# A change to a kernel

A Trainium2 kernel in raw Bass. Each change is traced through the code before it is run; then its result is given, and at the end why.

## The inputs

From the reference program:

~~~python
D_MODEL = 1024
BATCH = 1
SEQ = 512
DEPTH = 2
BRANCH_W = D_MODEL // 2
N_BRANCHES = 3
POOL_WINDOWS = (2, 4, 8, 16)
POOL_GROUPS = 4
POOL_GROUP_W = BRANCH_W // POOL_GROUPS
RET_HEADS = 4
RET_HEAD_DIM = BRANCH_W // RET_HEADS
RET_CHUNK = 128
ROPE_BASE = 10000.0
RWKV_HEAD_DIM = 64
RWKV_HEADS = BRANCH_W // RWKV_HEAD_DIM
RWKV_W_LORA = 64
RWKV_A_LORA = 64
RWKV_SHIFT_W = 3 * BRANCH_W + RWKV_W_LORA + RWKV_A_LORA
IN_SPLIT_SIZES = (BRANCH_W, BRANCH_W, BRANCH_W, BRANCH_W, BRANCH_W, BRANCH_W,
                  RWKV_SHIFT_W, BRANCH_W, N_BRANCHES * D_MODEL)
D_IN = sum(IN_SPLIT_SIZES)
NORM_EPS = 1e-6
RET_NORM_EPS = 1e-5
RWKV_NORM_EPS = 64e-5
DEPTH_2 = 1
HEAD_DIM = 64
N_HEADS_DIL = 8
N_HEADS_FOX = 8
D_DIL = N_HEADS_DIL * HEAD_DIM
D_FOX = N_HEADS_FOX * HEAD_DIM
D_MIX = D_DIL + D_FOX
D_IN_2 = 3 * D_DIL + 3 * D_FOX + N_HEADS_FOX
DILATED_BRANCHES = ((128, 1), (512, 4), (2048, 16))
SEG = 128
BLOCK_Q = 128
N_BUCKETS = 32
MAX_DISTANCE = 2048
def setup_inputs(seed=0):
    out = dict(first_inputs(seed))
    for name, value in second_inputs(seed + 1).items():
        if name != "x":
            out[name + "_2"] = value
    return out
def setup_inputs(seed=0):
    import zlib
    import numpy as np
    out = dict(_drawn_inputs(seed))
    spreads = {}
    factors = {'ret_norm_g': 3.015,
     'rwkv_w2': 4.266,
     'rwkv_a0': 3.454,
     'rwkv_ln_w': 3.297,
     'rwkv_ln_b': 8.0,
     'out_norm_dil_2': 3.667,
     'out_norm_fox_2': 2.961,
     'ffn_norm_2': 3.028,
     'b_router_group_2': 4.818,
     'b_router_expert_2': 8.0,
     'final_norm_2': 2.722}
    for name, (base, spread) in spreads.items():
        noise = np.random.default_rng([zlib.crc32(name.encode()), seed]).standard_normal(out[name].shape)
        drawn = base * np.exp(spread * noise) if base else spread * noise
        out[name] = __import__('jax').numpy.asarray(drawn.astype(out[name].dtype))
    for name, factor in factors.items():
        out[name] = (out[name] * factor).astype(out[name].dtype)
    return out
~~~

## The kernel

This version passes the check below. Parts that the changes do not touch are left out, as marked.

~~~python
import math
from contextlib import ExitStack
import numpy as np
import concourse.bass as bass
from concourse import mybir
F32 = mybir.dt.float32
FR = mybir.dt.float32r
I32 = mybir.dt.int32
ALU = mybir.AluOpType
ACT = mybir.ActivationFunctionType
AX_X = mybir.AxisListType.X
P = 128
T = 512
NT = T // P
D = 1024
KD = D // P
W = 512
CW = W // P
LAYERS = 2
RET_H, RET_D = 4, 128
RW_H, RW_D = 8, 64
WINDOWS = (2, 4, 8, 16)
RMS_EPS = 1e-6
# ... lines 24 to 32 left out
HD = 64
# ... lines 34 to 41 left out
SLOT = 80
# ... lines 43 to 46 left out
CHUNK = KD * P
RING = 3
FIRST, LAYER_B = {}, 0
# ... lines 50 to 55 left out
ATT_B = 6 * CW + KD
# ... lines 57 to 72 left out
_names = [("mean", P), ("ones", P), ("freq", 64), ("eps", 1), ("ident", P), ("blk64", P), ("gram", W), ("lvl", NL * P),
          ("ret_mask", W), ("ret_q", W), ("ret_k", 4), ("inv_count", 64), ("off", 2), ("causal", P),
          ("iota", SLOT), ("rev", EXPERTS), ("ids", TOP_K * NT), ("tiers", TIERS), ("more", TILES)]
CCOL, NCONST = {}, 0
# ... lines 77 to 83 stand in the diff
    out = np.zeros((P, NCONST), np.float32)
    def put(name, a):
        out[:, CCOL[name][0]:CCOL[name][1]] = a
    put("ident", np.eye(P))
    put("blk64", row // RW_D == col // RW_D)
    put("mean", np.full((P, P), 1.0 / D))
    put("ones", np.ones((P, P)))
# ... lines 91 to 94 left out
    scale = RET_D ** -0.5
# ... lines 96 to 123 left out
def program(nc, ada, wstream, lparams, gparams, consts, distances, experts, last_norm, x_in, pos_in, out):
    with ExitStack() as ctx:
        one_pass = {}
        def sb(name, shape, dt=F32, split=False):
            tensor = ctx.enter_context(nc.sbuf_tensor(name, shape, dt))
            if split:
                one_pass[name] = nc.alloc_sbuf_tensor_at(name + "_r", shape, FR, offset=nc.sbuf_base - 4 * math.prod(shape[1:]))
            return tensor
        def r(a):
            return bass.AP(tensor=one_pass[a.tensor.name], offset=a.offset, ap=a.ap)
        SEM, PER, given = {}, {}, {}
# ... lines 135 to 138 left out
        def inc(ins, name, by=1):
            given[name] = given.get(name, 0) + by
            ins.then_inc(SEM[name], by)
        wmem = sb("wmem", [P, 2 * RING, CHUNK], split=True)
        xT = sb("xT", [P, KD, T], split=True)
        hT = sb("hT", [P, KD, T], split=True)
        h_hi = sb("h_hi", [P, KD, T], split=True)
        lpar = sb("lpar", [P, NPAR])
        gpar = sb("gpar", [P, NGLOB])
        cst = sb("cst", [P, NCONST])
        slots = sb("slots", [P, 9, CW, T], split=True)
        br_pool = sb("br_pool", [P, CW, T], split=True)
        gm_mem = sb("gm_mem", [P, 4096], split=True)
        ztp = sb("ztp", [P, 3, 8, P], split=True)
        wu_sb = sb("wu_sb", [P, 2 * T])
# ... lines 154 to 159 stand in the diff
        c_act = sb("c_act", [P, KD])
        posi = sb("posi", [P, NT], I32)
        posf = sb("posf", [P, NT])
        cosT = sb("cosT", [P, NT, 64])
        sinT = sb("sinT", [P, NT, 64])
        hsum = sb("hsum", [P, 32])
        hvar = sb("hvar", [P, 32])
# ... lines 167 to 179 left out
        banks = ctx.enter_context(nc.psum_tensor("banks", [P, 8, T], F32))
# ... lines 181 to 183 left out
        def glob(name, c=None):
            a, b = GCOL[name]
            return gpar[:, a:b] if c is None else gpar[:, a + c:a + c + 1]
        def con(name, c=None):
# ... lines 188 to 193 stand in the diff
        zt, tt, pt = ztp[:, 0], ztp[:, 1], ztp[:, 2]
# ... lines 195 to 222 left out
        def job(name, drained, k):
            jobs.append((name, drained, k))
# ... lines 225 to 246 left out
        for i, what in enumerate("vbk"):
# ... lines 248 to 272 left out
        for i, what in enumerate("qkv"):
# ... lines 274 to 302 left out
                job(f"ada{cp}", "mods_step", cp)
# ... lines 304 to 309 stand in the diff
        chunk_used = [full_of(f"r{c}") for c in range(CW)] + [full_of("wl")]
# ... lines 311 to 319 left out
        assert len(chunk_used) == LAYER_B
        split_count = lambda b: b + 1 - sum(w <= b for w in WHOLE)
        for s in range(RING):
            sem(f"wload{s}", 16 * LAYER_B // RING)
# ... lines 324 to 330 stand in the diff
        sem("rope_arg")
        sem("rope_ready")
        LAYER_SEMS = []
        for name, per in (("bank_full", NJ), ("params_loaded", 16), ("x_done", 8), ("adaload0", 16 * ADA_B // 2), ("adaload1", 16 * ADA_B // 2),
                          ("ada_step", KD * ADA_B), ("mods_step", 4), ("omm_ready", 2), ("xsq_ready", 8), ("xsq_summed", 7),
                          ("rms_ready", 1), ("rms_sqrt", 1),
                          ("h_scaled", 8), ("h_ready", 8), ("mix_scaled", 13), ("mixed", 13), ("wl_tanh", 1),
# ... lines 338 to 356 left out
        def landed(engine, b, base=0):
            engine.wait_ge(SEM[f"wload{b % RING}"], base + 16 * (b // RING + 1))
# ... lines 359 to 368 left out
        def setup_sync(sp):
# ... lines 370 to 375 left out
            sp.dma_start(cst[:, 0:EARLY_CONST], consts[:, 0:EARLY_CONST]).then_inc(SEM["const_loaded"], 16)
            sp.dma_start(posi[:, :], pos_in).then_inc(SEM["pos_loaded"], 16)
            sp.dma_start(xT[:, :, :].rearrange("p k t -> p (k t)"), x_in).then_inc(SEM["x_loaded"], 16)
# ... lines 379 to 385 left out
            sp.dma_start(cst[:, EARLY_CONST:NCONST], consts[:, EARLY_CONST:NCONST]).then_inc(SEM["const_rest"], 16)
        def setup_tensor(pe):
# ... lines 388 to 393 left out
            def sums(i):
                b = BY_DVE[i]
                pe.wait_ge(SEM["first_step"], FIRST_STEPS * (i + 1))
# ... lines 397 to 403 left out
            for k in range(KD):
                pe.wait_ge(SEM["first_sq"], k + 1)
                mm = nc.tensor.matmul(banks[:, 1], con("mean"), hT[:, k, :], start=(k == 0), stop=(k == KD - 1))
# ... lines 407 to 412 stand in the diff
            for j in range(2):
                nc.tensor.matmul(banks[0:DIL_H, 2 + j, 0:HALF_ROW], gpar[0:BUCKETS + 1, a:a + DIL_H],
# ... lines 415 to 420 stand in the diff
            act.wait_ge(SEM["glob_loaded"], 16)
            nc.scalar.activation(c_act[:, :], glob("c"), ACT.Silu).then_inc(SEM["c_ready"], 1)
            act.wait_ge(SEM["x_loaded"], 16)
            for k in range(KD):
                nc.scalar.activation(hT[:, k, :], xT[:, k, :], ACT.Square).then_inc(SEM["first_sq"], 1)
# ... lines 426 to 431 stand in the diff
                    .then_inc(SEM["dr_drained"], 1)
# ... lines 433 to 438 left out
        def setup_vector(dve):
            v = nc.vector
            def rotary_angles():
# ... lines 442 to 462 left out
                rope(v.scalar_tensor_tensor(ang, turns, -1.0, turns, ALU.mult, ALU.max))
# ... lines 464 to 473 stand in the diff
                    w_k, c_k, acc = ada_first[:, b, k * 256:(k + 1) * 256], c_act[:, k:k + 1], acc_first[i][k % 2]
                    if k < 2:
                        ins = v.tensor_scalar(acc, w_k, c_k, None, ALU.mult)
                    else:
                        dve.wait_ge(SEM["first_step"], at + k - 1)
                        ins = v.scalar_tensor_tensor(acc, w_k, c_k, acc, ALU.mult, ALU.add)
                    ins.then_inc(SEM["first_step"], 1)
                dve.wait_ge(SEM["first_step"], at + KD)
                v.tensor_tensor(acc_first[i][0], acc_first[i][0], acc_first[i][1], ALU.add).then_inc(SEM["first_step"], 1)
            dve.wait_ge(SEM["glob_loaded"], 16)
            dve.wait_ge(SEM["ada_summed"], 1)
            mods = mods_mem[:, 0]
            v.tensor_tensor(mods[:, 8:24], banks[:, 0, 0:16], glob("b_first"), ALU.add).then_inc(SEM["first_mods"], 1)
            dve.wait_ge(SEM["first_mods"], 1)
            v.scalar_tensor_tensor(mods[:, 24:32], mods[:, 16:24], 1.0, glob("norm_first"), ALU.add, ALU.mult).then_inc(SEM["first_mods"], 1)
        def layer_sync(sp, L):
            def after(name, k):
                sp.wait_ge(SEM[name], L * PER[name] + k)
# ... lines 492 to 539 left out
        def layer_tensor(pe, L):
            state_ = {"job": 0}
            def after(name, k=None):
                pe.wait_ge(SEM[name], L * PER[name] + (PER[name] if k is None else k))
            def open_bank(name):
                j = state_["job"]
                assert jobs[j][0] == name, (name, jobs[j])
                if j >= 8 or L > 0:
                    drained, k = jobs[j - 8][1:]
                    after(drained, k if j >= 8 else k - PER[drained])
                state_["job"] = j + 1
                return banks[:, (L * NJ + j) % 8]
            def full(mm):
                inc(mm, "bank_full")
# ... lines 554 to 568 left out
            def project_tok(prefix, parts=range(2)):
                for b in parts:
                    o = [open_bank(f"{prefix}{b}{tp}") for tp in range(2)]
                    for half in range(2):
# ... lines 573 to 575 left out
                        for n in range(NT):
                            cols = slice(n % 2 * 256, n % 2 * 256 + 256)
# ... lines 578 to 591 left out
            if L == 0:
                pe.wait_ge(SEM["first_mods"], 2)
# ... lines 594 to 621 left out
            if L == 0:
                pe.wait_ge(SEM["const_rest"], 16)
# ... lines 624 to 626 left out
                full(nc.tensor.matmul(o, con("blk64"), X1[:, c, :], start=True, stop=True))
# ... lines 628 to 632 left out
                full(nc.tensor.matmul(o, con("blk64"), X3[:, c, :], start=True, stop=True))
# ... lines 634 to 660 left out
            for n in range(NT):
# ... lines 662 to 720 left out
                for h in range(RW_H):
                    cols = slice(h * 64, h * 64 + 64)
# ... lines 723 to 730 left out
                if n < NT - 1:
                    o_s = open_bank(f"s{n}")
                    for c in range(CW):
                        cols = slice(c * P, c * P + P)
# ... lines 735 to 737 left out
                for h in range(RW_H):
                    cols = slice(h * 64, h * 64 + 64)
# ... lines 740 to 742 left out
                if n < NT - 1:
                    for c in range(CW):
                        cols = slice(c * P, c * P + P)
# ... lines 746 to 768 left out
            for n in range(NT):
# ... lines 770 to 778 left out
                for h in range(RET_H):
                    cols = slice(h * P, h * P + P)
# ... lines 781 to 786 left out
                if n < NT - 1:
                    o = open_bank(f"kv{n}")
                    for h in range(RET_H):
                        cols = slice(h * P, h * P + P)
# ... lines 791 to 796 left out
            for cp in range(KD // 2):
# ... lines 798 to 815 left out
                if cp > 0:
# ... lines 817 to 819 left out
                        mm = nc.tensor.matmul(o[:, j:j + 1], ada_acc[j // 2][:, j % 2 * P:j % 2 * P + P], con("ones")[:, 0:1],
                                              start=True, stop=True)
                    full(mm)
            for c in range(KD):
                w, o = weights(FIRST["wo"] + c), open_bank(f"wo{c}")
                for k in range(KD):
                    if c == 0:
                        after("m_split", k + 1)
                    for i, (lhs, rhs) in enumerate(((w[0], m_hi[k]), (w[0], mT[:, k, :]), (w[1], m_hi[k]))):
# ... lines 829 to 838 stand in the diff
            def bank(name):
                after("bank_full", JOB[name] + 1)
                return banks[:, (L * NJ + JOB[name]) % 8]
            shift = mods_mem[:, L % 2, 8:16]
            def high(b, l=L):
                if b >= LAYER_B:
                    b, l = b - LAYER_B, L + 1
                if l == LAYERS:
                    w = landed(act, b, 16 * LAYERS * LAYER_B // RING)
                    nc.scalar.activation(r(chunk(b)[0]), w, ACT.Copy).then_inc(SEM["a_high"], 1)
                elif b not in WHOLE:
                    w = landed(act, b, l * PER[f"wload{b % RING}"])
                    inc(nc.scalar.activation(r(chunk(b)[0]), w, ACT.Copy), "w_high")
# ... lines 852 to 885 left out
            for c in range(CW):
                inc(nc.scalar.activation(pool_gate[:, c, :], bank(f"pg{c}"), ACT.Silu), "pg_ready")
                high(FIRST["pg"] + c + RING)
                if c == 1:
                    if L == 0:
                        act.wait_ge(SEM["const_rest"], 16)
# ... lines 892 to 963 left out
            for cp in range(KD // 2):
# ... lines 965 to 983 left out
                for i in range(3):
                    if i == 2 and cp == KD // 2 - 1:
                        merged_high(KD - 2)
                        merged_high(KD - 1)
# ... lines 988 to 998 stand in the diff
                dve.wait_ge(SEM[name], L * PER[name] + (PER[name] if k is None else k))
            def bank(name):
                after("bank_full", JOB[name] + 1)
                return banks[:, (L * NJ + JOB[name]) % 8]
            done = {}
            def step(ins, name):
                inc(ins, name)
                done[name] = done.get(name, 0) + 1
                after(name, done[name])
            now, mods = mods_mem[:, L % 2], mods_mem[:, (L + 1) % 2]
# ... lines 1009 to 1020 stand in the diff
                inc(v.scalar_tensor_tensor(r(hT[:, k, :]), hT[:, k, :], now[:, 8 + k:9 + k], r(h_hi[:, k, :]), ALU.add, ALU.subtract),
# ... lines 1022 to 1062 left out
                    last = v.tensor_tensor_scan(X2[:, c, t0:t0 + P], con("ones"), G_[:, c, t0:t0 + P], 0.0,
                                                ALU.mult, ALU.add)
# ... lines 1065 to 1076 left out
            if L == 0:
                dve.wait_ge(SEM["const_rest"], 16)
# ... lines 1079 to 1131 left out
                        last = v.scalar_tensor_tensor(state[:, c, :], state[:, c, :], e_end[:, c, n:n + 1], con("blk64"),
                                                      ALU.mult, ALU.mult)
                    inc(last, "s_ready")
                    after("s_ready", n + 1)
            def head_norm(z, squares, heads, width, eps, name, sqrt_name):
                z3 = z.rearrange("p n (h d) -> p (n h) d", d=width)
                q3 = squares.rearrange("p n (h d) -> p (n h) d", d=width)
                mean, var = hsum[:, 0:heads], hvar[:, 0:heads]
# ... lines 1140 to 1170 left out
            for h in range(RET_H):
                cols = slice(h * P, h * P + P)
# ... lines 1173 to 1245 left out
            def add_square(k):
                after("xsq_ready", k + 1)
                step(v.tensor_tensor(hT[:, 0, :], hT[:, 0, :], hT[:, k, :], ALU.add), "xsq_summed")
            after("x_back")
            for c in range(KD):
                inc(v.scalar_tensor_tensor(xT[:, c, :], bank(f"wo{c}"), mods[:, c:c + 1], xT[:, c, :],
                                           ALU.mult, ALU.add), "x_done")
# ... lines 1253 to 1260 stand in the diff
                pool.wait_ge(SEM[name], L * PER[name] + k)
            count = [0]
            def low(first, end):
                for b in range(first, end):
                    if b not in WHOLE:
                        after("w_high", split_count(b))
                        hi, lo = chunk(b)
                        inc(g.tensor_tensor(r(lo), lo, r(hi), ALU.subtract), "w_split")
            def step(ins):
                inc(ins, "pool_step")
                count[0] += 1
                after("pool_step", count[0])
# ... lines 1273 to 1278 left out
            if L == 0:
                pool.wait_ge(SEM["const_rest"], 16)
# ... lines 1281 to 1298 left out
            for n in range(NT):
# ... lines 1300 to 1306 left out
                if n > 0:
                    after("z_init", SUBS * (n + 1))
# ... lines 1309 to 1315 stand in the diff
        with nc.Block() as block:
            @block.sync
            def _(sp):
                setup_sync(sp)
                for L in range(LAYERS):
# ... lines 1321 to 1337 left out
            def _(pool):
                for L in range(LAYERS):
                    layer_gpsimd(pool, L)
        numbers = [SEM[name].num for name in LAYER_SEMS]
        assert numbers == list(range(numbers[0], numbers[-1] + 1))
        nc.sync.sem_clear(range(numbers[0], numbers[-1] + 1))
        nc.all_engine_barrier()
        layer_ctx.close()
# ... lines 1346 to 1351 stand in the diff
        pairs = [(kind, tb, h) for kind in range(2) for tb in range(NT) for h in range(0, DIL_H, 2)]
        PER_GRP = DIL_H // 2
        assert len(jobs) % 2 == 0
# ... lines 1355 to 1366 left out
        for what, done in (("hk", "h_tok"), ("xk", "x_tok")):
# ... lines 1368 to 1371 left out
        JOB = {name: j for j, (name, _, _) in enumerate(jobs)}
# ... lines 1373 to 1376 left out
        for kind in range(2):
            chunk_used += [full_of(f"{w}{c}") for w in (("qd", "kd"), ("qf", "kf"))[kind] for c in range(CW)]
            for b in range(2):
                chunk_used += [("half_read", 2 * kind + b + 1), full_of(f"v{'df'[kind]}{2 * b + 1}")]
        chunk_used += [full_of(f"ao{c}") for c in range(KD)]
# ... lines 1382 to 1388 stand in the diff
                     "f_high", "f_split", "hn_high", "hn_split", "oT_split"):
            sem(name)
        qd, kd, vd, qf, kf, vf = SL[:6]
# ... lines 1392 to 1398 left out
        squares_mem = slots[:, 6:8].rearrange("p s c t -> p (s c) t")
# ... lines 1400 to 1507 left out
        with nc.Block() as block:
            @block.sync
            def _(sp):
                def load_chunk(b):
                    name, count = chunk_used[b - RING]
                    sp.wait_ge(SEM[name], count)
                    sp.dma_start(wmem[:, b % RING], wstream[LAYERS * LAYER_B + b]).then_inc(SEM[f"wload{b % RING}"], 16)
                sp.dma_start(dil_rows.rearrange("h (p y) -> h p y", y=DIL_ROW),
                             dil_once.unsqueeze(1).broadcast_to([DIL_H, P, DIL_ROW])).then_inc(SEM["dr_spread"], 16)
                for b in range(RING, OUT + RING):
# ... lines 1518 to 1523 left out
                    if b == CW + DIL_H + 1:
                        sp.wait_ge(SEM["negc_step"], 4)
                        sp.dma_start(negc_once, f_sb).then_inc(SEM["negc_stored"], 16)
                        sp.wait_ge(SEM["negc_stored"], 16)
                        sp.dma_start(gm_mem[:, :], negc_once.rearrange("h t -> (h t)").unsqueeze(0).broadcast_to([P, FOX_H * T])) \
                          .then_inc(SEM["negc_loaded"], 16)
# ... lines 1530 to 1534 left out
                sp.wait_ge(SEM["att_full"], JOB[f"ot{KD - 1}"] + 1)
# ... lines 1536 to 1564 left out
            def _(pe):
                at = [0]
                def after(name, k):
                    pe.wait_ge(SEM[name], k)
                def open_bank(name):
                    j = at[0]
                    assert att_jobs[j][0] == name, (name, att_jobs[j])
                    if j >= RB:
                        after(*att_jobs[j - RB][1:])
                    at[0] = j + 1
                    return banks[:, j % RB]
                def full(mm):
                    mm.then_inc(SEM["att_full"], 1)
# ... lines 1578 to 1580 left out
                def feature_job(name, b, x, fresh=False):
                    w, o = [part.rearrange("p (k n) -> p k n", k=KD) for part in weights(b)], open_bank(name)
                    for k in range(KD):
                        if fresh:
                            after("oT_split", k + 1)
                        for i, (lhs, rhs) in enumerate(products(w, x)):
# ... lines 1587 to 1597 stand in the diff
                for j in range(2):
                    for k in range(KD):
# ... lines 1600 to 1603 left out
                for j in range(2):
                    for k in range(KD):
                        if j == 0:
                            after("hn_split", k + 1)
# ... lines 1608 to 1613 stand in the diff
                        continue
                    for b in range(2):
                        o = [open_bank(f"{what}{2 * b + tp}") for tp in range(2)]
                        for half in range(2):
                            w = [part.rearrange("p (k n) -> p k n", k=KD // 2) for part in weights(CW * i + 2 * b + half)]
                            for n in range(NT):
                                cols = slice(n % 2 * 256, n % 2 * 256 + 256)
# ... lines 1621 to 1656 left out
                def values(i):
# ... lines 1658 to 1664 left out
                    for e in range(2):
                        cols = slice((h + e) * HD, (h + e) * HD + HD)
# ... lines 1667 to 1698 left out
                    mm = nc.tensor.matmul(banks[:, COUNT_BANK, n:n + 1], squares_2[0][:, n * P:n * P + P], con("mean")[:, 0:1],
                                          start=True, stop=True)
# ... lines 1701 to 1731 left out
                def gate_up(e, half):
                    g, j = 2 * e + half, BLK["ab"[half], e]
                    if g < SPLIT_FROM:
# ... lines 1735 to 1737 left out
                        for kk in range(KD // 2):
                            cols = slice((4 * half + kk) * SLOT, (4 * half + kk + 1) * SLOT)
# ... lines 1740 to 1749 left out
                    for kk in range(KD // 2):
                        cols = slice((4 * half + kk) * SLOT, (4 * half + kk + 1) * SLOT)
# ... lines 1752 to 1800 left out
            def _(act):
                def after(name, k):
                    act.wait_ge(SEM[name], k)
# ... lines 1804 to 1823 stand in the diff
                nc.scalar.activation(f_tmp, f_tmp, ACT.Ln, bias=1.0).then_inc(SEM["f_act"], 1)
                for i, (z, what) in enumerate(((qd, "qd"), (kd, "kd"), (vd, "vd"), (qf, "qf"), (kf, "kf"), (vf, "vf"))):
                    for c in range(CW):
                        if what[0] == "v" and c % 2 == 0:
                            high(CW * i + c + RING)
                        o = bank(f"{what}{c}")
                        dst = z[:, c, :]
                        if what[0] == "v":
                            o = o.rearrange("p (n f) -> p n f", n=2)
                            dst = z[:, 2 * (c % 2):2 * (c % 2) + 2, (c // 2) * 256:(c // 2) * 256 + 256]
# ... lines 1834 to 1839 stand in the diff
                        after("o_sq", group)
                    nc.scalar.activation(u_sb[:, :], o_tok[group // NT][:, group % NT, :], ACT.Square,
# ... lines 1842 to 1863 left out
                nc.scalar.activation(hvar[:, 0:8], hvar[:, 0:8], ACT.Sqrt).then_inc(SEM["o_root"], 1)
# ... lines 1865 to 1870 left out
                for c in range(KD):
                    o = bank(f"ot{c}")
                    nc.scalar.activation(r(h_hi[:, c, :]), o, ACT.Copy, scale=glob("out_norm", c))
                    nc.scalar.activation(oT[:, c, :], o, ACT.Copy, scale=glob("out_norm", c)).then_inc(SEM["oT_ready"], 1)
                for c in range(KD):
                    after("x_att", c + 1)
                    nc.scalar.activation(squares_2[c], xT[:, c, :], ACT.Square).then_inc(SEM["n_sq"], 1)
                    nc.scalar.activation(h_gain[:, c, :], xT[:, c, :], ACT.Copy, scale=glob("ffn_norm", c)).then_inc(SEM["h_gained"], 1)
                    high(OUT + c + RING)
                after("sums_ready", 1)
                nc.scalar.activation(rstd_tok, banks[:, COUNT_BANK, 0:NT], ACT.Sqrt, bias=con("eps")).then_inc(SEM["t_root"], 1)
# ... lines 1882 to 1888 left out
                for n in range(NT):
                    nc.scalar.activation(h_rows[:, n, :].rearrange("p (i t) -> p i t", i=2), two_banks("hk", n), ACT.Copy,
                                         scale=rstd_tok[:, n:n + 1]).then_inc(SEM["h_tok"], 1)
                def expert_high(g):
# ... lines 1893 to 1899 left out
                    for i in range(2):
                        cols = slice(i * CHUNK, i * CHUNK + CHUNK)
                        nc.scalar.activation(r(raw_hi[g % NHI][:, cols]), raw[j % NRAW][:, cols], ACT.Copy).then_inc(SEM["eh_ready"], 1)
# ... lines 1903 to 1961 left out
                for n in range(NT):
                    act.wait_ge(SEM["z_added"], TOP_K * (n + 1))
                    nc.scalar.activation(back[n][0], x_rows[:, n, :], ACT.Square, accum_out=z_var[:, n:n + 1]).then_inc(SEM["z_sq"], 1)
                    act.wait_ge(SEM["z_sq"], n + 1)
                    nc.scalar.activation(z_var[:, n:n + 1], z_var[:, n:n + 1], ACT.Sqrt, scale=1.0 / D, bias=con("eps")).then_inc(SEM["z_root"], 1)
            @block.vector
            def _(dve):
                v = nc.vector
                count = {}
                def after(name, k):
                    dve.wait_ge(SEM[name], k)
                def bank(name):
                    dve.wait_ge(SEM["att_full"], JOB[name] + 1)
                    return banks[:, JOB[name] % RB]
                def step(ins, name):
# ... lines 1977 to 1990 stand in the diff
                def gather(group):
# ... lines 1992 to 1995 left out
                    step(v.reciprocal(inv, inv), "o_step")
# ... lines 1997 to 2004 stand in the diff
                step(v.tensor_scalar(f_sb, bank("f")[0:FOX_H, :], glob("b_forget")[0:FOX_H, :], None, ALU.add), "f_step")
                step(v.scalar_tensor_tensor(f_tmp, f_sb, -1.0, f_sb, ALU.mult, ALU.min), "f_step")
                step(v.tensor_scalar(f_sb, f_sb, 0.0, None, ALU.min), "f_step")
                after("f_act", 2)
                step(v.tensor_tensor(f_tmp, f_tmp, f_sb, ALU.subtract), "f_step")
                for n in range(NT):
# ... lines 2011 to 2016 stand in the diff
                    if kind:
                        after("negc_loaded", 16)
                        bias = neg_c[:, h:h + 2, 0:n]
                    else:
                        bias = bias_pair[h // 2][:, :, T - n:T]
# ... lines 2022 to 2039 left out
                for c in range(KD):
                    v.tensor_tensor(xT[:, c, :], bank(f"ao{c}"), xT[:, c, :], ALU.add).then_inc(SEM["x_att"], 1)
# ... lines 2042 to 2045 left out
                v.reciprocal(rstd_tok, rstd_tok).then_inc(SEM["t_rstd"], 1)
# ... lines 2047 to 2091 left out
                beside(v.tensor_tensor_scan(incl, con("ones")[:, 0:EXPERTS], extra, 0.0, ALU.mult, ALU.add))
# ... lines 2093 to 2106 left out
                v.tensor_tensor(tile_id, tile_id, con("ids").unsqueeze(2).broadcast_to([P, PAIRS, TILES]), ALU.mult).then_inc(SEM["places_ready"], 1)
# ... lines 2108 to 2121 left out
                def lower(g):
# ... lines 2123 to 2125 left out
                    for i in range(2):
                        cols = slice(i * CHUNK, i * CHUNK + CHUNK)
                        after("eh_ready", 2 * (g - SPLIT_FROM) + i + 1)
                        lo = raw[j % NRAW][:, cols]
                        v.tensor_tensor(r(lo), lo, r(raw_hi[g % NHI][:, cols]), ALU.subtract).then_inc(SEM["el_ready"], 1)
# ... lines 2131 to 2179 left out
                def normed(n):
                    dve.wait_ge(SEM["z_root"], n + 1)
                    v.reciprocal(z_var[:, n:n + 1], z_var[:, n:n + 1]).then_inc(SEM["z_rstd"], 1)
# ... lines 2183 to 2195 left out
            def _(pool):
                def low(first, end):
                    for b in range(first, end):
                        pool.wait_ge(SEM["a_high"], b + 1)
                        hi, lo = chunk(b)
# ... lines 2201 to 2207 stand in the diff
                    rows_in(pool, xs[e % NXS], t_idx[0:SLOT, e:e + 1]).then_inc(SEM[f"xs_loaded{e % NXS}"], 16)
                pool.wait_ge(SEM["h_stored"], 16 * NT)
# ... lines 2210 to 2228 left out
                def again():
                    for n in range(NT):
                        pool.wait_ge(SEM[f"gathered{n}"], 16 * TOP_K)
                        for k in range(TOP_K):
# ... lines 2233 to 2239 stand in the diff
    kcols = lambda a: a.reshape(a.shape[0] // P, P, a.shape[1]).transpose(1, 0, 2)
# ... lines 2241 to 2316 left out
~~~

## The check

Each version is built for the chip and then run in the instruction-level simulator with its race detector on. The run must end, and the outputs must be finite and agree with the reference within bounds. A version can fail by a data race, a semaphore race, a deadlock, NaN or inf, wrong values, a read of memory that it has not written, or a refusal by the build. The simulator fills memory that was never written with NaN and refuses most reads of bytes that still belong to an earlier tile.

## Change 1, to the kernel above

~~~diff
--- before.py
+++ after.py
@@ -77,7 +77,7 @@
 for _n, _w in _names:
     CCOL[_n] = (NCONST, NCONST + _w)
     NCONST += _w
-EARLY_CONST = CCOL["ident"][0]
+EARLY_CONST = CCOL["blk64"][0]
 def constants():
     i = np.arange(P)
     row, col = i[:, None], i[None, :]
@@ -154,6 +154,8 @@
         w_sb, u_sb = wu_sb[:, 0:T], wu_sb[:, T:2 * T]
         state = sb("state", [P, CW, P], split=True)
         rstd = sb("rstd", [P, T])
+        rcol = sb("rcol", [P, 2 * NT])
+        gains = sb("gains", [P, 2, KD])
         mods_mem = sb("mods_mem", [P, 2, 32])
         omm = sb("omm", [P, 13 + CW])
         e_end = sb("e_end", [P, CW, NT])
@@ -188,6 +190,16 @@
             a, b = CCOL[name]
             return cst[:, a:b] if c is None else cst[:, a + c:a + c + 1]
         ident = con("ident")
+        both_gains, gain_roots = gains[:, 0, :], gains[:, 1, :]
+        row_rstd = rcol[:, 0:NT]
+        def over_tokens(o, z):
+            for n in range(NT):
+                mm = nc.tensor.matmul(o[:, n:n + 1], z[:, n * P:n * P + P], con("mean")[:, 0:1], start=True, stop=True)
+            return mm
+        def to_features(o, cols):
+            for n in range(NT):
+                mm = nc.tensor.matmul(o[:, n * P:n * P + P], cols[:, n:n + 1].broadcast_to([P, P]), ident, start=True, stop=True)
+            return mm
         SL = [slots[:, i] for i in range(9)]
         R_, K_, X1, X2, X3, G_, V_, A_, KK = SL
         gm = gm_mem[:, :].rearrange("p (u k t) -> p u k t", u=8, k=4)
@@ -304,6 +316,7 @@
         for c in range(KD):
             job(f"wo{c}", "x_done", 1 + c)
         job("ss", "rms_sqrt", 1)
+        job("rb", "h_scaled", 16)
         NJ = len(jobs)
         JOB = {name: j for j, (name, _, _) in enumerate(jobs)}
         full_of = lambda name: ("bank_full", JOB[name] + 1)
@@ -324,7 +337,7 @@
         for b in range(SETUP_B):
             sem(f"ada_loaded{b}")
         for name in ("x_loaded", "const_loaded", "glob_loaded", "pos_loaded", "dist_loaded", "dr_full", "dr_drained", "dr_stored", "dr_spread",
-                     "first_step", "ada_summed", "first_mods", "first_sq", "first_sum", "first_root", "first_rstd", "const_rest", "a_high", "a_split"):
+                     "first_step", "ada_summed", "first_mods", "first_sq", "first_sum", "first_root", "first_turn", "first_rstd", "first_spread", "gain_step", "const_rest", "a_high", "a_split"):
             sem(name)
         sem("c_ready")
         sem("rope_step")
@@ -407,6 +420,10 @@
             mm.then_inc(SEM["first_sum"], 1)
             modulation(BY_PE[1])
             sums(0)
+            pe.wait_ge(SEM["first_root"], 1)
+            for n in range(NT):
+                mm = nc.tensor.matmul(banks[:, 4, n:n + 1], rstd[0:1, n * P:n * P + P], con("ones")[0:1, 0:1], start=True, stop=True)
+            mm.then_inc(SEM["first_turn"], 1)
             sums(1)
             pe.wait_ge(SEM["dist_loaded"], 16)
             a = GCOL["rel"][0]
@@ -415,6 +432,8 @@
                                  dist_sb[:, j * HALF_ROW:(j + 1) * HALF_ROW], start=True, stop=True).then_inc(SEM["dr_full"], 1)
             modulation(BY_PE[2])
             sums(2)
+            pe.wait_ge(SEM["first_rstd"], 1)
+            to_features(banks[:, 5], row_rstd).then_inc(SEM["first_spread"], 1)
             sums(3)
             sums(4).then_inc(SEM["ada_summed"], 1)
         def setup_scalar(act):
@@ -426,6 +445,9 @@
             act.wait_ge(SEM["const_loaded"], 16)
             act.wait_ge(SEM["first_sum"], 1)
             nc.scalar.activation(rstd[:, :], banks[:, 1], ACT.Sqrt, bias=con("eps")).then_inc(SEM["first_root"], 1)
+            nc.scalar.activation(gain_roots, glob("final_g"), ACT.Square).then_inc(SEM["gain_step"], 1)
+            act.wait_ge(SEM["gain_step"], 1)
+            nc.scalar.activation(gain_roots, gain_roots, ACT.Sqrt, scale=1.0 / RMS_EPS, bias=1.0).then_inc(SEM["gain_step"], 1)
             for j in range(2):
                 act.wait_ge(SEM["dr_full"], j + 1)
                 nc.scalar.activation(dil_sb[:, j * HALF_ROW:(j + 1) * HALF_ROW], banks[0:DIL_H, 2 + j, 0:HALF_ROW], ACT.Copy) \
@@ -464,10 +486,11 @@
                 v.tensor_scalar(ang, ang, -1.0, math.pi / 2, ALU.mult, ALU.add).then_inc(SEM["rope_arg"], 1)
             rotary_angles()
             dve.wait_ge(SEM["c_ready"], 1)
+            v.scalar_tensor_tensor(both_gains, glob("final_g"), RMS_EPS ** -0.5, glob("attn_norm"), ALU.mult, ALU.mult).then_inc(SEM["gain_step"], 1)
             for i, b in enumerate(BY_DVE):
                 if i == 3:
-                    dve.wait_ge(SEM["first_root"], 1)
-                    v.reciprocal(rstd[:, :], rstd[:, :]).then_inc(SEM["first_rstd"], 1)
+                    dve.wait_ge(SEM["first_turn"], 1)
+                    v.reciprocal(row_rstd, banks[:, 4, 0:NT]).then_inc(SEM["first_rstd"], 1)
                 dve.wait_ge(SEM[f"ada_loaded{b}"], 16)
                 at = FIRST_STEPS * i
                 for k in range(KD):
@@ -829,10 +852,14 @@
                         mm = nc.tensor.matmul(o, r(lhs[:, k, :]), r(rhs), start=(k == 0 and i == 0),
                                               stop=(k == KD - 1 and i == 2))
                 full(mm)
-            o = open_bank("ss")
-            after("xsq_summed")
-            full(nc.tensor.matmul(o, con("mean"), hT[:, 0, :], start=True, stop=True))
-            assert state_["job"] == NJ
+            if L + 1 < LAYERS:
+                o = open_bank("ss")
+                after("xsq_summed")
+                full(over_tokens(o, hT[:, 0, :]))
+                o = open_bank("rb")
+                after("rms_ready")
+                full(to_features(o, row_rstd))
+                assert state_["job"] == NJ
         def layer_scalar(act, L):
             def after(name, k=None):
                 act.wait_ge(SEM[name], L * PER[name] + (PER[name] if k is None else k))
@@ -988,11 +1015,13 @@
                     high(first + 6 + i + RING)
             for k in range(KD):
                 after("x_done", k + 1)
-                inc(nc.scalar.activation(hT[:, k, :], xT[:, k, :], ACT.Square), "xsq_ready")
+                scale = 1.0 if L + 1 < LAYERS else gain_roots[:, k:k + 1]
+                inc(nc.scalar.activation(hT[:, k, :], xT[:, k, :], ACT.Square, scale=scale), "xsq_ready")
                 if k < KD - 1:
                     high(FIRST["wo"] + k + RING)
-            inc(nc.scalar.activation(rstd[:, :], bank("ss"), ACT.Sqrt, bias=con("eps")), "rms_sqrt")
-            high(LAYER_B + RING - 1)
+            if L + 1 < LAYERS:
+                inc(nc.scalar.activation(row_rstd, bank("ss")[:, 0:NT], ACT.Sqrt, bias=con("eps")), "rms_sqrt")
+                high(LAYER_B + RING - 1)
         def layer_vector(dve, L):
             v = nc.vector
             def after(name, k=None):
@@ -1009,12 +1038,14 @@
             stage = glob("stage")[:, 32 * L:32 * L + 32]
             if L == 0:
                 dve.wait_ge(SEM["first_mods"], 2)
-                dve.wait_ge(SEM["first_rstd"], 1)
+                dve.wait_ge(SEM["first_spread"], 1)
+                every_rstd = banks[:, 5]
             else:
                 after("mods_step", 0)
-                after("rms_ready", 0)
+                after("bank_full", 0)
+                every_rstd = banks[:, ((L - 1) * NJ + JOB["rb"]) % 8]
             for k in range(KD):
-                inc(v.scalar_tensor_tensor(hT[:, k, :], xT[:, k, :], now[:, 24 + k:25 + k], rstd[:, :], ALU.mult, ALU.mult),
+                inc(v.scalar_tensor_tensor(hT[:, k, :], xT[:, k, :], now[:, 24 + k:25 + k], every_rstd, ALU.mult, ALU.mult),
                     "h_scaled")
             for k in range(KD):
                 after("h_high", k + 1)
@@ -1253,8 +1284,9 @@
                 if c >= 2:
                     add_square(c - 1)
             add_square(KD - 1)
-            after("rms_sqrt")
-            inc(v.reciprocal(rstd[:, :], rstd[:, :]), "rms_ready")
+            if L + 1 < LAYERS:
+                after("rms_sqrt")
+                inc(v.reciprocal(row_rstd, row_rstd), "rms_ready")
         def layer_gpsimd(pool, L):
             g = nc.gpsimd
             def after(name, k):
@@ -1309,7 +1341,7 @@
                     low(FIRST["retq"] + n - 1, FIRST["retq"] + n)
             low(FIRST["retq"] + 3, LAYER_B)
             if L == LAYERS - 1:
-                for b in range(RING):
+                for b in range(RING - 1):
                     pool.wait_ge(SEM["a_high"], b + 1)
                     hi, lo = chunk(b)
                     g.tensor_tensor(r(lo), lo, r(hi), ALU.subtract).then_inc(SEM["a_split"], 1)
@@ -1346,6 +1378,7 @@
         jobs = []
         job("ss1", "n_root", 1)
         job("f", "f_step", 1)
+        SPREAD_BANK, SUM_BANK = 6, 7
         for i, what in enumerate(("qd", "kd", "vd", "qf", "kf", "vf")):
             for c in range(CW):
                 job(f"{what}{c}", "qkv_ready", 4 * i + c + 1)
@@ -1382,7 +1415,7 @@
         assert len(chunk_used) == ATT_B
         OUT = 6 * CW
         for name in ("att_full", "bias_loaded", "h_stored", "fnorm_loaded",
-                     "n_sq", "sq_summed", "n_mean", "n_root", "n_out", "f_step", "f_act", "negc_step", "qkv_ready", "negc_stored", "negc_loaded",
+                     "n_sq", "sq_summed", "n_full", "n_mean", "n_root", "n_out", "x_summed", "x_scaled", "f_step", "f_act", "negc_step", "qkv_ready", "negc_stored", "negc_loaded",
                      "s_shifted", "s_max", "s_exp", "pt_ready", "pv_step", "o_step", "o_sq", "o_root", "o_scaled",
                      "oT_ready", "x_att", "h_gained", "sums_ready", "t_root", "t_rstd", "route_step", "route_exp", "chosen_ready", "rank_ready",
                      "places_ready", "tab_ready", "tile_ready", "tiles_ready", "idx_set", "h_tok", "x_tok", "half_read",
@@ -1587,11 +1620,9 @@
                             mm = nc.tensor.matmul(o, r(lhs[:, k, :]), r(rhs[:, k, :]),
                                                   start=(k == 0 and i == 0), stop=(k == KD - 1 and i == 2))
                     full(mm)
-                o = open_bank("ss1")
-                for k in range(KD):
-                    after("n_sq", k + 1)
-                    mm = nc.tensor.matmul(o, con("mean"), squares_mem[:, k, :], start=(k == 0), stop=(k == KD - 1))
-                full(mm)
+                full(over_tokens(open_bank("ss1"), hT[:, 0, :]))
+                after("n_mean", 1)
+                to_features(banks[:, SPREAD_BANK], row_rstd).then_inc(SEM["n_full"], 1)
                 after("f_split", 1)
                 o = [open_bank("f")[0:FOX_H, :], open_bank("qd0")]
                 w = [w_fk, [part.rearrange("p (k n) -> p k n", k=KD) for part in weights(0)]]
@@ -1608,6 +1639,13 @@
                         mm = nc.tensor.matmul(o[j], r(w[j][0][:, k, :]), r(hT[:, k, :]), start=False, stop=(k == KD - 1))
                     full(mm)
                 for i, what in enumerate(("qd", "kd", "vd", "qf", "kf", "vf")):
+                    if what == "qf":
+                        after("x_summed", KD - 1)
+                        over_tokens(banks[:, SUM_BANK], squares_mem[:, 0, :]).then_inc(SEM["n_full"], 1)
+                    if what == "kf":
+                        after("n_mean", 2)
+                        after("n_out", KD)
+                        to_features(banks[:, SPREAD_BANK], rcol[:, NT:2 * NT]).then_inc(SEM["n_full"], 1)
                     if what[0] != "v":
                         for c in range(1 if i == 0 else 0, CW):
                             feature_job(f"{what}{c}", CW * i + c, (h_hi, hT))
@@ -1804,20 +1842,16 @@
                 def bank(name):
                     act.wait_ge(SEM["att_full"], JOB[name] + 1)
                     return banks[:, JOB[name] % RB]
-                def mean_root():
-                    for k in range(KD):
-                        after("n_out", k + 1)
-                        nc.scalar.activation(squares_mem[:, k, :], xT[:, k, :], ACT.Square).then_inc(SEM["n_sq"], 1)
-                    nc.scalar.activation(rstd[:, :], bank("ss1"), ACT.Sqrt, bias=con("eps")).then_inc(SEM["n_root"], 1)
                 def high(b):
                     if b < ATT_B:
                         w = landed(act, b, 16 * LAYERS * LAYER_B // RING)
                         nc.scalar.activation(r(chunk(b)[0]), w, ACT.Copy).then_inc(SEM["a_high"], 1)
                 nc.scalar.activation(r(w_f[:, 0]), glob("w_f"), ACT.Copy).then_inc(SEM["f_high"], 1)
-                mean_root()
+                nc.scalar.activation(row_rstd, bank("ss1")[:, 0:NT], ACT.Sqrt, bias=con("eps")).then_inc(SEM["n_root"], 1)
                 for k in range(KD):
-                    after("n_out", KD + k + 1)
+                    after("n_out", k + 1)
                     nc.scalar.activation(r(h_hi[:, k, :]), hT[:, k, :], ACT.Copy).then_inc(SEM["hn_high"], 1)
+                high(RING - 1)
                 after("f_step", 2)
                 nc.scalar.activation(f_tmp, f_tmp, ACT.Exp).then_inc(SEM["f_act"], 1)
                 after("f_act", 1)
@@ -1834,6 +1868,12 @@
                         nc.scalar.activation(dst, o, ACT.Copy).then_inc(SEM["qkv_ready"], 1)
                         if what[0] != "v" or c % 2 == 1:
                             high(CW * i + c + RING)
+                        if what == "kd":
+                            for k in (2 * c, 2 * c + 1):
+                                nc.scalar.activation(squares_mem[:, k, :], xT[:, k, :], ACT.Square).then_inc(SEM["n_sq"], 1)
+                        if (what, c) == ("qf", 1):
+                            after("n_full", 2)
+                            nc.scalar.activation(rcol[:, NT:2 * NT], banks[:, SUM_BANK, 0:NT], ACT.Sqrt, bias=con("eps")).then_inc(SEM["n_root"], 1)
                 def token_squares(group):
                     after("o_step", 2 * group + 2)
                     if group:
@@ -1977,14 +2017,6 @@
                     ins.then_inc(SEM[name], 1)
                     count[name] = count.get(name, 0) + 1
                     after(name, count[name])
-                def scale(out_, gain):
-                    for k in range(KD):
-                        v.scalar_tensor_tensor(out_[:, k, :], xT[:, k, :], glob(gain, k), rstd[:, :], ALU.mult, ALU.mult) \
-                            .then_inc(SEM["n_out"], 1)
-                def norm(out_, gain):
-                    after("n_root", 1)
-                    step(v.reciprocal(rstd[:, :], rstd[:, :]), "n_mean")
-                    scale(out_, gain)
                 def add_square(k):
                     after("n_sq", KD + k + 1)
                     step(v.tensor_tensor(squares_2[0], squares_2[0], squares_2[k], ALU.add), "sq_summed")
@@ -1997,8 +2029,13 @@
                     o = banks[:, 6 + group % 2].rearrange("p (h d) -> p h d", h=DIL_H)
                     step(v.tensor_tensor(o_tok[kind][:, tb, :].rearrange("p (h d) -> p h d", h=DIL_H), o,
                                          inv.unsqueeze(2).broadcast_to([P, DIL_H, HD]), ALU.mult), "o_step")
-                scale(xT, "final_g")
-                norm(hT, "attn_norm")
+                after("gain_step", 3)
+                after("n_root", 1)
+                v.reciprocal(row_rstd, row_rstd).then_inc(SEM["n_mean"], 1)
+                after("n_full", 1)
+                for k in range(KD):
+                    v.scalar_tensor_tensor(hT[:, k, :], xT[:, k, :], both_gains[:, k:k + 1], banks[:, SPREAD_BANK], ALU.mult, ALU.mult) \
+                        .then_inc(SEM["n_out"], 1)
                 for k in range(KD):
                     after("hn_high", k + 1)
                     v.tensor_tensor(r(hT[:, k, :]), hT[:, k, :], r(h_hi[:, k, :]), ALU.subtract).then_inc(SEM["hn_split"], 1)
@@ -2011,6 +2048,16 @@
                     first = 0.0 if n == 0 else f_sb[:, n * P - 1:n * P]
                     step(v.tensor_tensor_scan(f_sb[:, n * P:n * P + P], con("ones")[0:FOX_H, :], f_tmp[:, n * P:n * P + P],
                                               first, ALU.mult, ALU.add), "negc_step")
+                for k in range(1, KD):
+                    after("n_sq", k + 1)
+                    step(v.tensor_tensor(squares_mem[:, 0, :], squares_mem[:, 0, :], squares_mem[:, k, :], ALU.add), "x_summed")
+                after("n_root", 2)
+                v.reciprocal(rcol[:, NT:2 * NT], rcol[:, NT:2 * NT]).then_inc(SEM["n_mean"], 1)
+                after("n_full", 3)
+                for k in range(KD):
+                    v.scalar_tensor_tensor(xT[:, k, :], xT[:, k, :], glob("final_g", k), banks[:, SPREAD_BANK], ALU.mult, ALU.mult) \
+                        .then_inc(SEM["x_scaled"], 1)
+                after("x_scaled", KD)
                 after("bias_loaded", 16 * DIL_H)
                 for i, (kind, tb, h) in enumerate(pairs):
                     n = (tb + 1) * P
@@ -2201,7 +2248,7 @@
                         nc.gpsimd.tensor_tensor(r(lo), lo, r(hi), ALU.subtract).then_inc(SEM["a_split"], 1)
                 pool.wait_ge(SEM["f_high"], 1)
                 nc.gpsimd.tensor_tensor(r(w_f[:, 1]), glob("w_f"), r(w_f[:, 0]), ALU.subtract).then_inc(SEM["f_split"], 1)
-                low(RING, ATT_B)
+                low(RING - 1, ATT_B)
                 def gather(e):
                     if e >= NXS:
                         pool.wait_ge(SEM["turned"], e - NXS + 1)
@@ -2233,7 +2280,8 @@
                             results_in(pool, n, k).then_inc(SEM["again"], 16)
                 further(pool, body, again)
         for name, n in given.items():
-            assert n == LAYERS * PER[name] or name.startswith("wload"), (name, n, PER[name])
+            once = {"bank_full": 2, "rms_sqrt": 1, "rms_ready": 1}.get(name, 0)
+            assert n == LAYERS * PER[name] - once or name.startswith("wload"), (name, n, PER[name])
 def pack(i):
     f = lambda n: np.asarray(i[n])
     col = lambda a: a.reshape(-1, P).T
~~~

### Trace

1. The diff, in order.
 - `EARLY_CONST` moves to `blk64`, so `ident` joins the first constant load.
 - New SBUF: `rcol` [P, 8] and `gains` [P, 2, 8]. Growth is small.
 - New helpers: `over_tokens` (4 columns) and `to_features` (spread back to [P, 512]).
 - New job `rb`, drained by `h_scaled` 16.
 - New semaphores: `first_turn`, `first_spread`, `gain_step`.
 - Setup PE: a turn into bank 4 and a spread into bank 5.
 - Setup ACT: Square, wait and Sqrt on `gain_roots`.
 - Setup DVE: `both_gains`, and the reciprocal of bank 4 into `row_rstd`.
 - Layer PE, ACT and DVE: `ss` and `rb` only in layer 0; `h_scaled` reads PSUM; the last layer's squares are scaled by `gain_roots`.
 - Pool: the last layer splits `RING - 1` chunks and attention starts at `RING - 1`.
 - Attention block: banks 6 and 7, `n_full`, `x_summed`, `x_scaled`; the final-gain scaling comes later.
 - The end count becomes `LAYERS * PER[name] - once`.

2. Constants. The names run mean, ones, freq, eps, ident, blk64, so the early load now ends after `ident`. `to_features` in setup reads `ident` after `first_rstd`, which follows `first_turn`, `first_root` and ACT's `const_loaded` wait of 16. The bytes are present and ordered before the read.

3. The helpers. `over_tokens` computes z[:, tokens].T @ mean column, a [128, 1] result per n, in columns 0 to 3 of one bank. `to_features` uses column n repeated 128 times as the stationary operand against `ident`, giving out[m, t] = cols[t] for every m. Each matmul has `start=True` on disjoint columns. The Trainium skill says `first_mm` clears bits and not data, so finished columns survive. The setup turn uses a [1, 128] stationary row and a [1, 1] moving operand; its output is [128, 1]. The shapes agree.

4. Setup order on PE and DVE. PE waits `first_root` after `sums(0)`, and DVE needs `first_turn` only at i = 3. `sums(0)` needs DVE's i = 0 only. PE's wait on `first_rstd` comes after `sums(2)` (DVE i = 2), and `sums(3)` follows it. ACT reaches `first_root` from `first_sum`, which stands before all of this. No cycle is found. Whether `modulation` also uses bank 4 or 5 lies in omitted lines.

5. The new ACT lines in setup are:
 `activation(gain_roots, glob("final_g"), ACT.Square).then_inc(SEM["gain_step"], 1)`
 `act.wait_ge(SEM["gain_step"], 1)`
 `activation(gain_roots, gain_roots, ACT.Sqrt, ...).then_inc(SEM["gain_step"], 1)`.
 The wait is meant for the Square's result. Is the Square the only thing that can bring `gain_step` to 1?

6. It is not. DVE also runs `v.scalar_tensor_tensor(both_gains, ...).then_inc(SEM["gain_step"], 1)`. Its printed wait just before is `c_ready` 1, which ACT raises by its Silu, before the eight squares. ACT's Square stands behind `first_sum`, which PE raises after `first_sq` and the constants. PE reaches `first_sum` before `sums(0)`, the first printed place where it depends on DVE. So nothing printed puts the DVE increment after ACT's wait, and nothing puts the Square before it.

7. Two schedules follow. If the Square lands first, `gain_step` goes 0 to 1 by ACT and the wait means what it should. If DVE's increment lands first, the wait already holds when ACT reaches it, and the Sqrt may start while the Square is still writing `gain_roots`. Could ACT's own queue order save the data? The Trainium skill calls ACT's queue FIFO, but its VectorE page reports stale same-engine reads without a semaphore, a ScalarE accumulator used as the next scale among them. Whatever the data does, the value 1 can be met by two increments on different engines. The later `after("gain_step", 3)` needs all three and is sound; the wait for 1 is not. Lines 442 to 462 of `rotary_angles` are omitted. They precede the DVE increment, so a wait there could delay it, but the printed lines give no order with the ACT wait.

8. The remaining places: bank 5 and layer 0. Layer 0's first eight jobs do not wait in `open_bank`. DVE reads bank 5 in eight `h_scaled` steps. The split of hT comes after all eight on DVE, needing `h_high`, so a projection that consumes finished hT comes later. This seems ordered, though the exact waits are omitted.

9. Job `rb`. Layer 0 writes it after `rms_ready`. Layer 1 reads `banks[:, ((L - 1) * NJ + JOB["rb"]) % 8]` after `bank_full` NJ. The reuse in layer 1 (j = 7) waits `h_scaled` at 1·8 + (16 − 8) = 16, which is right. Totals: `bank_full` 2·NJ − 2; `rms_sqrt` and `rms_ready` 2·1 − 1 each. The assertion agrees.

10. Ring. The removed `high(LAYER_B + RING - 1)` was the third `a_high` in the last layer. Pool now waits only for 2 there. Attention's `high(RING - 1)` supplies chunk 2, and `low(RING - 1, ATT_B)` waits for `a_high` 3. Closed.

11. Values. The last layer squares x·sqrt(g²/eps + 1), so the root is of mean(x²) + mean(g²x²)/eps + eps. With gain g·a·eps^−0.5 this gives g·a·x over sqrt(mean(g²x²) + eps·(mean(x²) + eps)), the two norms in one. Correct.

12. Attention order. `x_summed` 7 needs `n_sq` 8, which ACT raises while copying `kd` c = 3. PE then writes bank 7 before `qf`; ACT's second root comes after `qf1` with `n_full` 2; DVE raises `n_mean` 2; PE spreads before `kf` after `n_out` 8, so bank 6's first readers are done. xT is overwritten only after that, with its squares already taken. No cycle appears.

13. Ranking. The only fault the printed lines establish is `gain_step`, raised by both ACT and DVE with a wait for 1 between them. It occurs in setup, ahead of every other new access. Its direct form is an ambiguous semaphore wait; a data race on `gain_roots` is the secondary form, possible on the schedule where DVE comes first. The forecast is a report of a semaphore race.

Verdict before the run: it fails with a semaphore race (chance of passing: 14 in 100).

### Result

The version failed with a semaphore race.

~~~text
SemaphoreRace: Activation (I-7773) waits for semaphore $129 gain_step >= 1, which can be met by DVE (I-8845) (incremented it to 1) and also by Activation (I-7771) (incremented it to 2): on hardware the wait may pass after either.
~~~

## Trying a fix

Steps 5 to 7 found this fault. The waiting I-7773 is ACT's Sqrt, I-7771 is its Square on `gain_roots`, and I-8845 is DVE's `both_gains` product; all share `gain_step`, $129. The DVE product needs its own semaphore, while `gain_step` stays with ACT.

~~~diff
--- before.py
+++ after.py
@@ -341,4 +341,5 @@
             sem(name)
         sem("c_ready")
+        sem("gains_ready")
         sem("rope_step")
         sem("rope_arg")
@@ -487,5 +488,5 @@
             rotary_angles()
             dve.wait_ge(SEM["c_ready"], 1)
-            v.scalar_tensor_tensor(both_gains, glob("final_g"), RMS_EPS ** -0.5, glob("attn_norm"), ALU.mult, ALU.mult).then_inc(SEM["gain_step"], 1)
+            v.scalar_tensor_tensor(both_gains, glob("final_g"), RMS_EPS ** -0.5, glob("attn_norm"), ALU.mult, ALU.mult).then_inc(SEM["gains_ready"], 1)
             for i, b in enumerate(BY_DVE):
                 if i == 3:
@@ -1016,4 +1017,6 @@
             for k in range(KD):
                 after("x_done", k + 1)
+                if L + 1 == LAYERS and k == 0:
+                    act.wait_ge(SEM["gain_step"], 2)
                 scale = 1.0 if L + 1 < LAYERS else gain_roots[:, k:k + 1]
                 inc(nc.scalar.activation(hT[:, k, :], xT[:, k, :], ACT.Square, scale=scale), "xsq_ready")
@@ -2030,5 +2033,5 @@
                     step(v.tensor_tensor(o_tok[kind][:, tb, :].rearrange("p (h d) -> p h d", h=DIL_H), o,
                                          inv.unsqueeze(2).broadcast_to([P, DIL_H, HD]), ALU.mult), "o_step")
-                after("gain_step", 3)
+                after("gains_ready", 1)
                 after("n_root", 1)
                 v.reciprocal(row_rstd, row_rstd).then_inc(SEM["n_mean"], 1)
~~~

Only ACT now raises `gain_step`, so 1 means the Square and 2 means the Sqrt, which the last layer awaits before it reads `gain_roots`. DVE awaits `gains_ready` before reading `both_gains`. No new wait crosses engines, so no cycle is added. One more semaphore must fit, likely so. The main risk is a second fault hidden so far, in the reordered attention block or its memory shared through left-out lines. Chance of passing: 77 in 100.

The patched version passed the check.

The run confirms that the patched version meets every part of the check; it was not run on a chip. The patch cures the fault: ACT alone raises `gain_step`, and no part of the change is given up. That the wait for 2 before the last layer's squares is needed is not proven. That the semaphore fits and that attention hid no second fault were guesses at left-out lines; the run bears both out.

## Why change 1 failed

The rule is the message's: a wait that different increments can meet may pass after either. With increments of 1, as here, one that the wait did not count is safe only when it is ordered after the wait, or after the increments that the wait counted. Before the change neither `gain_step` nor the gain tensors existed. The nearest old lines, ACT's root and DVE's reciprocal of `rstd`, used `first_root` and `first_rstd`, each raised by one engine in the printed lines.

A chip could be harmed: the Sqrt could read `gain_roots` before the Square has written it, giving wrong scales for the last layer's squares. The Trainium skill reports stale same-engine reads without a semaphore on DVE, and for a ScalarE accumulator output; a plain ScalarE read after write like this one was not run on a chip here.

The trace in hindsight. The forecast before the run was right. Step 5 asked who else raises `gain_step`, step 6 found DVE's increment, and step 7 drew the two schedules; the message shows the one with DVE first.

One phrase in step 13 overreaches: "ahead of every other new access". The PE turn into bank 4 stands behind `sums(0)`, which waits for DVE, and behind `first_root`, which ACT raises with the instruction before the Square, so nothing printed orders it after the faulty wait.

The recounted numbers in steps 9 to 12 hold: 1·8 + 8 = 16, 2·NJ − 2, `a_high` 3, and the merged norm. Steps 4, 7 and 8 named omitted lines; the result settles the doubt in step 7 about `rotary_angles` delaying DVE. The message names no data race on `gain_roots`, the secondary form of steps 7 and 13, and the patched version passes with the race detector on.

To carry over. When equal increments that nothing orders share one semaphore, from two engines or from DMAs in flight, check each wait below the full total: unless every increment that the wait does not count is ordered after the wait or after the increments that it counts, the count does not say whose work is done.
